# A change to a kernel

A Trainium2 kernel in raw Bass. Each change is traced through the code before it is run; then its result is given, and at the end why.

## The inputs

From the reference program:

~~~python
D_MODEL = 1024
BATCH = 1
SEQ = 256
DEPTH = 2
N_MIXERS = 4
F32 = jnp.float32
ROPE_THETA = 10000.0
DEEPNORM_ALPHA = (2.0 * DEPTH) ** 0.25
DEEPNORM_BETA = (8.0 * DEPTH) ** -0.25
LN_EPS = 1e-5
NEG_INF = -1e30
D_FF = ((8 * D_MODEL + 3 * 256 - 1) // (3 * 256)) * 256
RWKV_HEAD_DIM = 64
RWKV_HEADS = D_MODEL // RWKV_HEAD_DIM
RWKV_LORA_DECAY = 64
RWKV_LORA_ICLR = 64
RWKV_LORA_GATE = 128
RWKV_GN_EPS = 64e-5
GDN_HEAD_DIM = 128
GDN_HEADS = D_MODEL // GDN_HEAD_DIM
GDN_CONV = 4
GDN_CHUNK = 64
GDN_QKV = 3 * GDN_HEADS * GDN_HEAD_DIM
GDN_PROJ = 4 * GDN_HEADS * GDN_HEAD_DIM + 2 * GDN_HEADS
DIFF_HEADS = 8
DIFF_HEAD_DIM = D_MODEL // (2 * DIFF_HEADS)
ATTN_Q_BLOCK = 128
SWA_HEAD_DIM = 64
SWA_Q_HEADS = D_MODEL // SWA_HEAD_DIM
SWA_KV_HEADS = SWA_Q_HEADS // 8
SWA_WINDOW = 128
SWA_QKV = (SWA_Q_HEADS + 2 * SWA_KV_HEADS) * SWA_HEAD_DIM
N_META = 16
BLOCK = 128
SSD_HEADS = 8
SSD_HEAD_DIM = 64
SSD_D = SSD_HEADS * SSD_HEAD_DIM
SSD_GROUPS = 2
SSD_STATE = 64
def setup_inputs(seed=0):
    out = dict(first_inputs(seed))
    for name, value in second_inputs(seed + 1).items():
        if name != "x":
            out[name + "_2"] = value
    return out
def setup_inputs(seed=0):
    import zlib
    import numpy as np
    out = dict(_drawn_inputs(seed))
    spreads = {}
    factors = {'rwkv_w1': 8.0,
     'rwkv_w2': 8.0,
     'rwkv_a0': 5.752,
     'rwkv_k_k': 4.178,
     'rwkv_gn_g': 8.0,
     'rwkv_gn_b': 8.0,
     'gdn_norm_g': 8.0,
     'conv_b_2': 6.205,
     'd_skip_2': 8.0,
     'ssd_norm_g_2': 7.804,
     'fox_f_b_2': 27.984,
     'mla_q_norm_g_2': 8.0,
     'mla_kv_norm_g_2': 8.0}
    for name, (base, spread) in spreads.items():
        noise = np.random.default_rng([zlib.crc32(name.encode()), seed]).standard_normal(out[name].shape)
        drawn = base * np.exp(spread * noise) if base else spread * noise
        out[name] = jnp.asarray(drawn.astype(out[name].dtype))
    for name, factor in factors.items():
        out[name] = (out[name] * factor).astype(out[name].dtype)
    return out
~~~

## The kernel

This version passes the check below. Parts that the changes do not touch are left out, as marked.

~~~python
from contextlib import ExitStack
import numpy as np
import concourse.bass as bass
from concourse import mybir
ALU = mybir.AluOpType
ACT = mybir.ActivationFunctionType
F32 = mybir.dt.float32
F32R = mybir.dt.float32r
AX_X = mybir.AxisListType.X
P = 128
D = 1024
DT = D // P
# ... lines 13 to 21 left out
HIGHS = 3
# ... lines 23 to 28 left out
FIRST = 2
PROJECTION_PIECES = 3
PIECE_SLABS = 4
ADA_SLABS = len(PIECES) * PIECE_SLABS
# ... lines 33 to 91 left out
def low_by_vector_engine(q):
    n = max(i for i in range(len(STAGES)) if STAGE_AT[i] <= q)
    return STAGES[n] == "ffn" and HIGHS <= q - STAGE_AT[n] < HIGHS + FT
# ... lines 95 to 179 left out
class Counts:
    def __init__(self):
        self.sent, self.taken, self.last = {}, {}, None
    def sig(self, sem):
        self.sent[sem] = self.sent.get(sem, 0) + 1
        self.last = (sem, self.sent[sem])
        return sem
# ... lines 187 to 189 left out
def first_and_second_block(nc, stream, ada, params, consts, xin, cin, meta, out):
# ... lines 191 to 195 left out
    nv, na, ng = nc.vector, nc.scalar, nc.gpsimd
    with ExitStack() as ctx:
# ... lines 198 to 203 left out
        arena_at = high_at + 4 * HIGHS * BLOCKS * P
# ... lines 205 to 210 left out
        high = over("high", [P, HIGHS, BLOCKS, P], F32R, high_at)
        ada_ring = over("ada_ring", [P, HIGHS, 2, D], F32, high_at)
# ... lines 213 to 219 left out
        cond = sb("cond", [P, DT])
        one = sb("one", [P, 1])
        acc = sb("acc", [P, 2, D])
# ... lines 223 to 241 left out
        ada_loaded = [sem(f"ada_loaded{n}") for n in range(HIGHS)]
        ada_used, first_piece, later_piece = sem("ada_used"), sem("first_piece"), sem("later_piece")
        piece_summed, ada_scaled = sem("piece_summed"), sem("ada_scaled")
# ... lines 245 to 250 left out
        vstep, astep, pool_step = sem("vector_step"), sem("scalar_step"), sem("pool_step")
# ... lines 252 to 292 left out
        def x_sums(half, T):
            return acc[:, 0, TALL * half:TALL * half + T]
        def square_sums(T):
            return acc[:, 1, 0:T]
# ... lines 297 to 343 left out
        spare = ada_ring.rearrange("p a b f -> p (a b f)")
# ... lines 345 to 377 left out
        def _(sp):
            slabs = -(-len(M) // BLOCKS)
            def ada_slab(a):
                if a >= HIGHS:
                    sp.wait_ge(ada_used, a - HIGHS + 1)
                sp.dma_start(ada_ring[:, a % HIGHS], ada[a]).then_inc(ada_loaded[a % HIGHS], 16)
            def slab(s):
# ... lines 385 to 387 left out
            sp.dma_start(cond[:, :], cin).then_inc(cond_loaded, 16)
            for a in range(HIGHS):
# ... lines 390 to 392 left out
            for a in range(HIGHS, FIRST * PIECE_SLABS):
                ada_slab(a)
            slab(0)
            sp.dma_start(con[:, 0:CC["_late"]], consts[:, 0:CC["_late"]]).then_inc(consts_loaded, 16)
            sp.dma_start(masks, consts[:, CC["_n"]:CC["_all"]]).then_inc(masks_loaded, 16)
            for s in range(1, RING):
                slab(s)
            for s in range(RING, PROJ_SLABS + RING):
                slab(s)
                if s - RING < PROJECTION_PIECES * PIECE_SLABS:
                    ada_slab(FIRST * PIECE_SLABS + s - RING)
            for a in range((FIRST + PROJECTION_PIECES) * PIECE_SLABS, ADA_SLABS):
# ... lines 405 to 407 left out
            for s in range(PROJ_SLABS + RING, slabs):
                slab(s)
# ... lines 410 to 415 left out
        def _(eng):
# ... lines 417 to 453 left out
            def split_block(key):
# ... lines 455 to 468 left out
                return high[:, q % HIGHS, n % BLOCKS, :], ring_low[:, s % RING, n % BLOCKS, :]
# ... lines 470 to 611 left out
            def sum_piece(n, b, ready):
                eng.wait_ge(ready, pe.nth(ready))
                eng.wait_ge(*freed(b))
                for f in range(DT):
                    m = mm(bank[b][:, f:f + 1], acc[:, n % 2, P * f:P * f + P], one[:, :], True, True, hold=f == 7)
                    if f == 7:
                        m.then_inc(piece_summed, 1)
                prev[b] = "vector"
            def stream_slab(a):
                q = a % PIECE_SLABS
                if a == (FIRST + PROJECTION_PIECES) * PIECE_SLABS:
                    eng.wait_ge(conds_ready, 1)
                eng.wait_ge(ada_loaded[a % HIGHS], 16 * (a // HIGHS + 1))
                if q == 0:
                    eng.wait_ge(*freed(6))
                for k in range(2):
                    for h in range(2):
                        o = 64 * k + 32 * h
                        m = mm(bank[6][o:o + 32, 0:512], CONDS[:, 2 * q + k], ada_ring[:, a % HIGHS, k, 512 * h:512 * h + 512],
                               q == 0, q == PIECE_SLABS - 1, hold=k and h)
                        if k and h:
                            m.then_inc(ada_used, 1)
            def sum_rows(n):
                eng.wait_ge(rows_ready, pe.nth(rows_ready))
                eng.wait_ge(*freed(7))
                for f in range(DT):
                    m = mm(bank[7][:, f:f + 1], acc[:, n % 2, P * (f % 4):P * (f % 4) + P], cm("own_half", 1, f // 4), True,
                           True, hold=f == 7)
                    if f == 7:
                        m.then_inc(piece_summed, 1)
                prev[6], prev[7] = None, "vector"
            for n in range(FIRST):
                sum_piece(n, n, first_piece)
# ... lines 645 to 687 left out
            sum_piece(FIRST, 6, later_piece)
# ... lines 689 to 695 left out
            sum_piece(FIRST + 1, 7, later_piece)
            sum_piece(FIRST + 2, 6, later_piece)
# ... lines 698 to 704 left out
            for q in range(PIECE_SLABS):
                stream_slab(PIECE_SLABS * (FIRST + PROJECTION_PIECES) + q)
            eng.wait_ge(a2p, pe.nth(a2p))
            sum_rows(FIRST + PROJECTION_PIECES)
# ... lines 709 to 759 left out
                    if l < 5:
                        for cc in range(2):
                            rows = half_rows(cc)
                            mm(bank[b][rows, P * u:P * u + 64], XR[rows, g, u // 2, u % 2, 1], ZR[rows, g, u], True, True)
                    for cc in range(2):
                        rows = half_rows(cc)
                        last = u == 3 and cc
                        m = mm(bank[b][rows, P * u + 64:P * u + P], ZR[rows, g, u], XR[rows, g, u // 2, u % 2, 1], True,
                               True, hold=last)
                        if last:
                            m.then_inc(told(b, "vector"), 1)
            def solve_sides(g):
                for tau in range(2):
                    b = FACTOR_BANKS[g][tau]
                    eng.wait_ge(*freed(b))
                    for e in range(2):
                        for cc in range(2):
                            rows = half_rows(cc)
                            last = e and cc
                            m = mm(bank[b][rows, 64 * e:64 * e + 64], GRAM[rows, g, e, tau, 1, 0:64],
                                   TOKENS[g][rows, tau, 0, half_rows(e)], True, True, hold=last)
                            if last:
                                m.then_inc(told(b, "scalar"), 1)
            def solve(g):
                for tau in range(2):
                    b = FACTOR_BANKS[g][tau]
                    eng.wait_ge(sides_ready, pe.nth(sides_ready))
                    for e in range(2):
                        for cc in range(2):
                            rows = half_rows(cc)
                            last = e and cc
                            m = mm(bank[b][rows, P * e:P * e + P], XR[rows, g, e, tau, 1], SIDES[g][rows, tau, e], True,
                                   True, hold=last)
                            if last:
                                m.then_inc(told(b, "scalar"), 1)
            def chunk_results(g):
                eng.wait_ge(solved_ready, pe.nth(solved_ready, 2))
                for b in CHUNK_BANKS[g]:
                    eng.wait_ge(*freed(b))
                T_, S_ = TOKENS[g], SOLVED[g]
                four = [(e, cc) for cc in range(2) for e in range(2)]
                for tau in range(2):
                    o = P * tau
                    to = lambda e, cc, at: bank[CHUNK_BANKS[g][cc]][half_rows(e), at:at + 64]
                    gram = lambda e, cc, src: GRAM[half_rows(cc), g, e, tau, src, 64:P]
                    for e, cc in four:
                        mm(to(e, cc, o), S_[half_rows(cc), tau, e, 0:64], gram(e, cc, 0), True, True)
                    for e, cc in four:
                        mm(to(e, cc, o + 64), S_[half_rows(cc), tau, e, 64:P], gram(e, cc, 0), True, False)
                    for e, cc in four:
                        last = tau and e and cc
                        m = mm(to(e, cc, o + 64), T_[half_rows(cc), tau, 0, half_rows(e)], gram(e, cc, 1), False, True,
                               hold=last)
                        if last:
                            m.then_inc(full["vector"][CHUNK_BANKS[g][1]], 1)
                    states = [(e, cc) for e, cc in four if 2 * tau + cc < 3]
                    for e, cc in states:
                        mm(to(e, cc, 256 + o), T_[half_rows(cc), tau, 2, half_rows(e)], S_[half_rows(cc), tau, e, 64:P],
                           True, False)
                    for e, cc in states:
                        mm(to(e, cc, 256 + o), T_[half_rows(cc), tau, 1, half_rows(e)],
                           T_[half_rows(cc), tau, 0, half_rows(e)], False, True)
                    for e, cc in states:
                        if tau or cc:
                            last = tau and e
                            m = mm(to(e, cc, 320 + o), S_[half_rows(cc), tau, e, 0:64],
                                   T_[half_rows(cc), tau, 2, half_rows(e)], True, True, hold=last)
                            if last:
                                m.then_inc(full["vector"][CHUNK_BANKS[g][0]], 1)
                for b in CHUNK_BANKS[g]:
                    prev[b] = "scalar"
            for i in range(DT // 2):
                if i in (0, 2):
                    eng.wait_ge(v2p, pe.nth(v2p))
                for g in range(2):
# ... lines 835 to 841 stand in the diff
                    for g in range(2):
# ... lines 843 to 851 stand in the diff
                    solve_sides(g)
                for g in range(2):
                    solve(g)
                for g in range(2):
                    chunk_results(g)
            def bonus_spread(q, b):
                eng.wait_ge(*freed(b))
                for e in range(2):
                    m = mm(bank[b][:, SEQ * e:SEQ * e + SEQ], cm("hselT", P, P * (2 * q + e)), small[:, 1, 0:SEQ],
                           True, True, hold=e)
                m.then_inc(closing(b, "vector"), 1)
            def less_mean(q):
                eng.wait_ge(v2p, pe.nth(v2p))
                for e in range(2):
                    m = mm(bank[q][:, SEQ * e:SEQ * e + SEQ], mask64("less_head_mean", P), tl(5, 2 * q + e), True, True, hold=e)
                m.then_inc(told(q, "scalar"), 1)
                prev[q] = "vector"
            def variance(q):
                b = 4 + q % 2
                eng.wait_ge(head_squared, pe.nth(head_squared))
                eng.wait_ge(*freed(b))
                for e in range(2):
                    m = mm(bank[b][:, SEQ * e:SEQ * e + SEQ], HEAD_MEAN, tl(3, 2 * q + e), True, True, hold=e)
                m.then_inc(closing(b, "scalar"), 1)
            prev[4] = None
            for c in (1, 2):
                eng.wait_ge(state_ready, pe.nth(state_ready))
                stream_slab(PIECE_SLABS * (len(PIECES) - 2) + c - 1)
                eng.wait_ge(*freed(c))
                for j in range(DT):
                    for e in range(2):
                        rows = half_rows(e)
                        last = j == 7 and e
                        m = mm(bank[c][rows, 64 * j:64 * j + 64], arena[rows, 9, j, 64 * (c - 1):64 * c],
                               arena[rows, (3, 4)[c - 1], j, 0:64], True, True, hold=last)
                        if last:
                            m.then_inc(closing(c, "vector"), 1)
                bonus_spread(2 * c - 2, (4, 7)[c - 1])
                bonus_spread(2 * c - 1, (5, 3)[c - 1])
            eng.wait_ge(state_ready, pe.nth(state_ready))
            stream_slab(PIECE_SLABS * (len(PIECES) - 1) - 2)
            stream_slab(PIECE_SLABS * (len(PIECES) - 1) - 1)
            for j in range(DT):
                b = B4[j % 4]
                eng.wait_ge(*freed(b))
                if j >= 4:
                    eng.wait_ge(v2p, pe.nth(v2p))
                for c in (1, 2, 3):
                    for e in range(2):
                        rows = half_rows(e)
                        last = c == 3 and e
                        m = mm(bank[b][rows, 64 * c:64 * c + 64], arena[rows, (3, 4, 6)[c - 1], j, 0:64],
                               tl(7, j)[rows, 64 * c:64 * c + 64], True, True, hold=last)
                        if last:
                            m.then_inc(told(b, "vector"), 1)
            for q in range(4):
                less_mean(q)
            variance(0)
            variance(1)
            sum_rows(len(PIECES) - 2)
            variance(2)
            variance(3)
            for q in range(PIECE_SLABS):
                stream_slab(PIECE_SLABS * (len(PIECES) - 1) + q)
            sum_rows(len(PIECES) - 1)
            eng.wait_ge(late_loaded, 16)
            out_projection("rwkv_out", 0, 8, lambda k: tl(5, k), SEQ, in_pairs=v2p)
            norm(SEQ)
            ffn("ffn_in", "ffn_in", "ffn_out", 0, SEQ, FT)
            norm(SEQ)
            first_four("gdn", [("gdn_in", 0, n) for n in range(4)], SEQ, [told(b, "vector") for b in B4])
            prev[0:4] = ["conv"] * 4
            eng.wait_ge(*freed(4))
            eng.wait_ge(*freed(5))
            w_high, w_low = split_block(("gdn_ba", 0, 0, 0))
# ... lines 927 to 1264 left out
        def _(eng):
# ... lines 1266 to 1289 left out
            def weights_high(q):
                s = HL[q]
                eng.wait_ge(slab_loaded[s % RING], 16 * (s // RING + 1))
                if q >= HIGHS:
                    eng.wait_ge(slab_used, HL[q - HIGHS] + 1)
                act(high[:, q % HIGHS], ring[:, s % RING], ACT.Copy).then_inc(a.sig(high_ready), 1)
            def scaled(a_slab):
                at = a_slab % HIGHS
                eng.wait_ge(ada_loaded[at], 16 * (a_slab // HIGHS + 1))
                for half in range(2):
                    k = 2 * (a_slab % PIECE_SLABS) + half
                    piece = a_slab // PIECE_SLABS
                    to = ada_ring[:, at, half] if k else acc[:, piece % 2]
                    if k == 0:
                        eng.wait_ge(piece_summed, piece - 1)
                    act(to, ada_ring[:, at, half], ACT.Copy, scale=cond[:, k:k + 1]).then_inc(a.sig(ada_scaled), 1)
            def piece_rows(n):
                eng.wait_ge(ada_used, PIECE_SLABS * (n + 1))
                eng.wait_ge(piece_summed, n - 1)
                act(acc[:, n % 2, 0:512], bank[6][:, :], ACT.Copy).then_inc(a.sig(rows_ready), 1)
# ... lines 1310 to 1354 left out
                    b = banks[n % len(banks)]
                    eng.wait_ge(full_for_scalar[b], a.nth(full_for_scalar[b]))
                    act(dst(n), bank[b][:, 0:T], func, **{k: v(n) for k, v in kw.items()}).then_inc(a.sig(last if last and n == n_tiles - 1 else free["scalar"][b]), 1)
            eng.wait_ge(cond_loaded, 16)
            act(cond[:, :], cond[:, :], ACT.Silu).then_inc(a.sig(cond_ready), 1)
            eng.wait_ge(inputs_loaded, 48)
            B4 = [0, 1, 2, 3]
            copies(8, B4, lambda n: tl(4, n))
            eng.wait_ge(full_for_scalar[4], a.nth(full_for_scalar[4]))
            act(small[0:64, 0, 0:SEQ], bank[4][0:64, 0:SEQ], ACT.Tanh).then_inc(a.sig(a2p), 1)
            eng.wait_ge(full_for_scalar[5], a.nth(full_for_scalar[5]))
            act(small[64:128, 0, 0:SEQ], bank[5][64:128, 0:SEQ], ACT.Copy).then_inc(a.sig(a2p), 1)
            for n in range(8):
                for half, dst in ((0, 5), (1, 6)):
                    b = 2 * (n % 2) + half
                    eng.wait_ge(full_for_scalar[b], a.nth(full_for_scalar[b]))
                    act(tl(dst, n), bank[b][:, 0:SEQ], ACT.Sigmoid, bias=pc("a0" if half else "w0", n)).then_inc(a.sig(free["scalar"][b]), 1)
            def key_square(q):
                if q > 1:
                    eng.wait_ge(key_normed, q - 1)
                act(KEY_TEMP[q % 2], KEYS[q], ACT.Square).then_inc(a.sig(key_squared), 1)
            def key_scale(q):
                b, x = (5, 7)[q % 2], KEY_TEMP[q % 2]
                eng.wait_ge(full_for_scalar[b], a.nth(full_for_scalar[b]))
                act(x, bank[b][:, :].rearrange("p (n f) -> p n f", n=2), ACT.Ln, scale=64.0,
                    bias=cols[:, 61:62]).then_inc(a.sig(free["scalar"][b]), 1)
                eng.wait_ge(*a.last)
                act(x, x, ACT.Exp, scale=-0.5).then_inc(a.sig(key_scaled), 1)
            na.preload_act_table_set("natural_log_exp_and_others")
            eng.wait_ge(v2a, a.nth(v2a))
            key_square(0)
            key_square(1)
            for n in range(8):
                b = B4[n % 4]
                eng.wait_ge(full_for_scalar[b], a.nth(full_for_scalar[b]))
                act(tl(7, n), bank[b][:, 0:SEQ], ACT.Copy).then_inc(a.sig(free["scalar"][b]), 1)
                scaled(FIRST * PIECE_SLABS + n)
                if n in (2, 3):
                    key_scale(n - 2)
                if n == 4:
                    key_square(2)
                    key_square(3)
                if n in (5, 6):
                    key_scale(n - 3)
            for n in range(8):
                b = B4[n % 4]
                eng.wait_ge(full_for_scalar[b], a.nth(full_for_scalar[b]))
                act(tl(8, n), bank[b][:, 0:SEQ], ACT.Copy).then_inc(a.sig(free["scalar"][b]), 1)
                if n % 2:
                    scaled((FIRST + 2) * PIECE_SLABS + n // 2)
            eng.wait_ge(full_for_scalar[4], a.nth(full_for_scalar[4]))
            act(small[:, 1, 0:SEQ], bank[4][:, 0:SEQ], ACT.Sigmoid).then_inc(a.sig(a2p), 1)
            copies(8, B4, lambda n: tl(US, n, SEQ, META), last=a2v)
            eng.wait_ge(full_for_scalar[5], a.nth(full_for_scalar[5]))
            act(small[0:16, 1, 0:SEQ], bank[5][0:16, 0:SEQ], ACT.Copy).then_inc(a.sig(a2p), 1)
            def decay_powers(h):
                x = lambda i: arena[:, i, 4 * h:4 * h + 4, 0:SEQ]
                eng.wait_ge(v2a, a.nth(v2a))
                reads_decayed = a.last
                act(x(5), x(5), ACT.Exp, scale=-DECAY_SCALE).then_inc(a.sig(a2v), 1)
                if h == 0:
                    eng.wait_ge(*reads_decayed)
                act(x(9), x(9), ACT.Exp, scale=DECAY_SCALE).then_inc(a.sig(a2v), 1)
            eng.wait_ge(v2a, a.nth(v2a))
            act(slot(3)[:, :, 0:SEQ], slot(9)[:, :, 0:SEQ], ACT.Exp, scale=-DECAY_SCALE).then_inc(a.sig(a2v), 1)
            decay_powers(0)
            piece_rows(FIRST + PROJECTION_PIECES)
            for i in range(DT // 2):
                for g in range(2):
                    for tau in range(2):
                        b = 4 + tau
                        eng.wait_ge(full_for_scalar[b], a.nth(full_for_scalar[b]))
                        act(TOKENS[g][:, tau], bank[b][:, 0:384].rearrange("p (n f) -> p n f", n=3), ACT.Copy).then_inc(a.sig(astep), 1)
                        act(SIDES[g][:, tau, :, 0:64], bank[b][:, 384:512].rearrange("p (n f) -> p n f", n=2), ACT.Copy).then_inc(a.sig(free["scalar"][b]), 1)
                for g in range(2):
                    eng.wait_ge(full_for_scalar[g], a.nth(full_for_scalar[g]))
# ... lines 1431 to 1437 stand in the diff
                        eng.wait_ge(full_for_scalar[b], a.nth(full_for_scalar[b]))
                        act(SIDES[g][:, tau, :, 64:P], bank[b][:, 0:P].rearrange("p (n f) -> p n f", n=2), ACT.Copy).then_inc(a.sig(sides_ready), 1)
                for g in range(2):
                    for tau in range(2):
                        b = FACTOR_BANKS[g][tau]
                        eng.wait_ge(full_for_scalar[b], a.nth(full_for_scalar[b]))
                        act(SOLVED[g][:, tau], bank[b][:, 0:256].rearrange("p (n f) -> p n f", n=2), ACT.Copy).then_inc(a.sig(solved_ready), 1)
                for g in range(2):
                    for cc in (1, 0):
                        b, j = CHUNK_BANKS[g][cc], 2 * i + g
                        eng.wait_ge(chunk_added, a.nth(chunk_added))
                        halves = lambda s: tl(s, j).rearrange("p (c h f) -> p c h f", c=2, h=2)[:, :, cc]
                        act(halves(5), bank[b][:, 0:256].rearrange("p (c q f) -> p c q f", c=2, q=2)[:, :, 1], ACT.Copy).then_inc(a.sig(astep), 1)
                        if cc:
                            act(tl(2, j)[:, 64:P], bank[b][:, 256:320], ACT.Copy).then_inc(a.sig(free["scalar"][b]), 1)
                        else:
                            act(halves(2), bank[b][:, 256:512].rearrange("p (c h f) -> p c h f", c=2, h=2)[:, :, 0], ACT.Copy).then_inc(a.sig(a2v if j == DT - 1 else free["scalar"][b]), 1)
            piece_rows(len(PIECES) - 2)
            na.preload_act_table_set("natural_log_exp_and_others")
            heads = lambda q: arena[:, 3, 2 * q:2 * q + 2, 0:SEQ]
            in_bank = lambda b: bank[b][:, :].rearrange("p (n f) -> p n f", n=2)
            for q in range(4):
                eng.wait_ge(full_for_scalar[q], a.nth(full_for_scalar[q]))
                act(heads(q), in_bank(q), ACT.Square).then_inc(a.sig(head_squared), 1)
            for q in range(4):
                b = 4 + q % 2
                eng.wait_ge(full_for_scalar[b], a.nth(full_for_scalar[b]))
                act(heads(q), in_bank(b), ACT.Ln, bias=cols[:, 60:61]).then_inc(a.sig(free["scalar"][b]), 1)
                eng.wait_ge(*a.last)
                act(heads(q), heads(q), ACT.Exp, scale=-0.5).then_inc(a.sig(head_scaled), 1)
            piece_rows(len(PIECES) - 1)
            norm(SEQ, next_highs(0)), norm_out(0, SEQ)
            ffn(0, SEQ)
            norm(SEQ, next_highs(1)), norm_out(1, SEQ), bases(1, SEQ)
            rows8 = lambda n, T=SEQ, r=8: arena[0:r, 9, n, 0:T]
            def soft(r, T, alog, b, b_abs):
                act(bank[b_abs][0:r, 0:T], bank[b][0:r, 0:T], ACT.Abs).then_inc(a.sig(astep), 1)
                eng.wait_ge(*a.last)
                act(cols[0:r, 48:49], pc(alog, rows=r), ACT.Exp).then_inc(a.sig(astep), 1)
                act(bank[b_abs][0:r, 0:T], bank[b_abs][0:r, 0:T], ACT.Exp, scale=-1.0).then_inc(a.sig(a2v), 1)
            for n in range(24):
                b = n % 4
                if n == 3:
                    eng.wait_ge(full_for_scalar[4], a.nth(full_for_scalar[4]))
                    act(rows8(0), bank[4][0:8, 0:SEQ], ACT.Sigmoid).then_inc(a.sig(astep), 1)
                    eng.wait_ge(full_for_scalar[5], a.nth(full_for_scalar[5]))
                    act(bank[5][0:8, 0:SEQ], bank[5][0:8, 0:SEQ], ACT.Identity, bias=pc("gdn_dtb", rows=8)).then_inc(a.sig(astep), 1)
                    eng.wait_ge(*a.last)
                    soft(8, SEQ, "gdn_alog", 5, 4)
                eng.wait_ge(conv_done[b], a.nth(conv_done[b]))
                act(tl((2, 4, 5)[n // 8], n % 8), XX[:, b].rearrange("p a f -> p (a f)"), ACT.Silu).then_inc(a.sig(conv_taken), 1)
                if n % 2 == 0:
                    weights_high(STAGE_AT[1] + HIGHS + n // 2)
            na.preload_act_table_set("natural_log_exp_and_others")
            for c in range(4):
                t = slice(64 * c, 64 * c + 64)
                act(rows8(5)[:, t], rows8(4)[:, t], ACT.Exp, scale=-1.0,
                    bias=rows8(4)[:, 64 * c + 63:64 * c + 64]).then_inc(a.sig(a2p if c == 3 else astep), 1)
            eng.wait_ge(*a.last)
            act(slot(8)[:, :, 0:SEQ], slot(2)[:, :, 0:SEQ], ACT.Square).then_inc(a.sig(head_squared), 1)
            def pair_scales(slot_, q, b, scale, guard, t0=0):
                x = arena[:, slot_, 2 * q:2 * q + 2, t0:t0 + SEQ]
                eng.wait_ge(full_for_scalar[b], a.nth(full_for_scalar[b]))
                act(x, in_bank(b), ACT.Ln, scale=scale, bias=guard).then_inc(a.sig(free["scalar"][b]), 1)
                eng.wait_ge(*a.last)
                act(x, x, ACT.Exp, scale=-0.5).then_inc(a.sig(head_scaled), 1)
            def query_and_key_scales(i):
                pair_scales((8, 3)[i // 4], i % 4, 5 + i % 3, (float(P), 1.0)[i // 4], cols[:, (57, 61)[i // 4]:(58, 62)[i // 4]])
            for n in range(24, 32):
                b = n % 4
                eng.wait_ge(full_for_scalar[b], a.nth(full_for_scalar[b]))
                act(tl(6, n - 24), bank[b][:, 0:SEQ], ACT.Copy).then_inc(a.sig(free["scalar"][b]), 1)
                if n % 2 == 0 and HIGHS + n // 2 < STAGE_SLABS["gdn"]:
                    weights_high(STAGE_AT[1] + HIGHS + n // 2)
                if n == 24:
                    act(slot(3)[:, :, 0:SEQ], slot(4)[:, :, 0:SEQ], ACT.Square).then_inc(a.sig(head_squared), 1)
# ... lines 1514 to 1565 left out
            def mixer(l):
                for n in range(6):
# ... lines 1568 to 1576 left out
                    if n % 2 == 0:
                        weights_high(STAGE_AT[4 + 3 * l] + HIGHS + n // 2)
                for n in range(13):
# ... lines 1580 to 1591 left out
                    if n % 2 == 0 and HIGHS + (n + 6) // 2 < STAGE_SLABS["mixer"]:
                        weights_high(STAGE_AT[4 + 3 * l] + HIGHS + (n + 6) // 2)
# ... lines 1594 to 1666 left out
        def _(eng):
# ... lines 1668 to 1670 left out
            def residual(T, coef=None, scale=1.0):
# ... lines 1672 to 1682 left out
                for j in range(DT):
# ... lines 1684 to 1705 left out
                    if j >= 4:
                        eng.wait_ge(resid_ready, v.sent[resid_ready])
# ... lines 1708 to 1761 left out
            def weights_low(q):
                eng.wait_ge(high_ready, q + 1)
                nv.tensor_tensor(ring_low[:, HL[q] % RING], ring[:, HL[q] % RING], high[:, q % HIGHS].bitcast(F32),
                                 ALU.subtract).then_inc(low_by_vector, 1)
            def ffn(n, T):
                q0 = STAGE_AT[n]
                weights_low(q0 + HIGHS)
                for f in range(FT):
# ... lines 1770 to 1782 left out
                    if f < FT - 1:
                        weights_low(q0 + HIGHS + 1 + f)
            def modulation(n, b):
                i, q = PIECES[n]
                at = slice(8 * q, 8 * q + 8)
                eng.wait_ge(piece_summed, n + 1)
# ... lines 1789 to 1802 left out
            nv.tensor_copy(CONDS[:, :, 0], cond[:, :]).then_inc(v.sig(conds_ready), 1)
            for n in range(FIRST):
                for k in range(DT):
                    a = PIECE_SLABS * n + k // 2
                    w_k = ada_ring[:, a % HIGHS, k % 2]
                    if k % 2 == 0:
                        eng.wait_ge(ada_loaded[a % HIGHS], 16 * (a // HIGHS + 1))
                    if k == 0:
                        nv.tensor_scalar(acc[:, n], w_k, cond[:, 0:1], None, ALU.mult).then_inc(v.sig(vstep), 1)
                    else:
                        eng.wait_ge(*v.last)
                        nv.scalar_tensor_tensor(out=acc[:, n], in0=w_k, scalar=cond[:, k:k + 1], in1=acc[:, n],
                                                op0=ALU.mult, op1=ALU.add).then_inc(v.sig(ada_used if k % 2 else vstep), 1)
                eng.wait_ge(*v.last)
                nv.tensor_copy(acc[:, n, 0:1], acc[:, n, 0:1]).then_inc(v.sig(first_piece), 1)
# ... lines 1818 to 1825 left out
            for n in range(FIRST):
# ... lines 1827 to 1862 left out
            modulation(FIRST, 6)
# ... lines 1864 to 1900 left out
            modulation(FIRST + 1, 7)
            modulation(FIRST + 2, 6)
# ... lines 1903 to 1954 left out
            modulation(FIRST + PROJECTION_PIECES, 7)
            for i in range(DT // 2):
# ... lines 1957 to 1973 left out
                modulation(FIRST + PROJECTION_PIECES + 1 + i, 7)
# ... lines 1975 to 1996 left out
            eng.wait_ge(free["vector"][3], v.sent[free["vector"][3]])
# ... lines 1998 to 2007 left out
            scaled = {}
            for q in range(5):
                if q < 4:
# ... lines 2011 to 2013 left out
                    scaled[q] = v.last
                if q:
                    eng.wait_ge(*scaled[q - 1])
# ... lines 2017 to 2292 left out
                weighted(2)
                ssd_out(l, 1)
                masked(2)
                weighted(3)
                masked(3)
                finish(0)
                finish(1)
                ssd_out(l, 2)
                ssd_out(l, 3)
                finish(2)
                finish(3)
                masked(4)
                masked(5)
                for g, b in enumerate(SSD_SUM_BANKS):
                    eng.wait_ge(full_for_vector[b], v.nth(full_for_vector[b]))
                    nv.tensor_scalar(small[:, g, 0:T], bank[b][:, 0:T], 1.0 / 256, EPS_LN, ALU.mult, ALU.add).then_inc(v.sig(free["vector"][b]), 1)
                nv.memset(cols[:, 59:60], 0.0).then_inc(v.sig(v2a), 1)
                finish(4)
                finish(5)
                masked(6)
                masked(7)
                eng.wait_ge(a2v, v.nth(a2v))
                for j in range(4):
                    nv.scalar_tensor_tensor(out=tl(US, j, T), in0=tl(US, j, T), scalar=pc(f"ssd_g{l}", j),
                                                 in1=small[:, j // 2, 0:T], op0=ALU.mult, op1=ALU.mult).then_inc(v.sig(v2p if j == 3 else vstep), 1)
                finish(6)
                finish(7)
            def ssd_out(l, j):
                b = 6 + j % 2
                eng.wait_ge(full_for_vector[b], v.nth(full_for_vector[b]))
                nv.scalar_tensor_tensor(out=tl(US, j, T), in0=tl(2, j, T), scalar=pc(f"dskip{l}", j), in1=bank[b][:, 0:T],
                                             op0=ALU.mult, op1=ALU.add).then_inc(v.sig(free["vector"][b]), 1)
                eng.wait_ge(*v.last)
                nv.tensor_tensor(tl(US, j, T), tl(US, j, T), tl(3, j, T), ALU.mult).then_inc(v.sig(v2a if j == 3 else vstep), 1)
            for l in range(DEPTH):
                ffn(3 + 3 * l, T)
                residual(T, scale=0.5)
                norm(4 + 3 * l, T)
                mixer(l)
                Tm = after_mixer(l)
                residual(Tm)
                norm(5 + 3 * l, Tm)
                ffn(5 + 3 * l, Tm)
                residual(Tm, scale=0.5)
                norm(6 + 3 * l, Tm)
        @block.gpsimd
        def _(eng):
            g = Counts()
            g.sent[ada_used] = FIRST * PIECE_SLABS
            def rest(out, whole, part, signal):
                ng.tensor_tensor(out, whole, part, ALU.subtract).then_inc(signal, 1)
            def weights_low(q):
                eng.wait_ge(high_ready, q + 1)
                rest(ring_low[:, HL[q] % RING], ring[:, HL[q] % RING], high[:, q % HIGHS].bitcast(F32), low_by_gpsimd)
            def base_sums(T):
                t0 = xview(T)
                eng.wait_ge(base_ready, g.nth(base_ready))
                for half, js in ((0, (1, 2, 3)), (1, (5, 6))):
                    s_ = x_sums(half, T)
                    for j in js:
                        if j > 4 * half + 1:
                            eng.wait_ge(*g.last)
                        first = tl(XAS, 4 * half, T, t0) if j == 4 * half + 1 else s_
                        ng.tensor_tensor(s_, first, tl(XAS, j, T, t0), ALU.add).then_inc(g.sig(sums_ready if j == 6 else pool_step), 1)
            def stage(n, T, To):
                q0 = STAGE_AT[n]
                weights_low(q0)
                weights_low(q0 + 1)
                eng.wait_ge(input_low, g.nth(input_low, DT))
                weights_low(q0 + 2)
                base_sums(To)
                if STAGES[n] == "ffn":
                    for f in range(FT):
                        eng.wait_ge(hidden_ready, g.nth(hidden_ready))
                        rest(hidden_rest(f, T), tl(6 + f // DT, f % DT, T), hidden_high(f, T).bitcast(F32), hidden_low)
                for q in range(q0 + HIGHS, STAGE_AT[n + 1]):
                    if not low_by_vector_engine(q):
                        weights_low(q)
            eng.wait_ge(ada_used, FIRST * PIECE_SLABS)
            for n in range(FIRST, FIRST + PROJECTION_PIECES):
                for k in range(DT):
                    a = PIECE_SLABS * n + k // 2
                    w_k = ada_ring[:, a % HIGHS, k % 2]
                    eng.wait_ge(ada_scaled, g.nth(ada_scaled))
                    if k:
                        if k > 1:
                            eng.wait_ge(*g.last)
# ... lines 2380 to 2385 stand in the diff
                if n == 3:
                    eng.wait_ge(a2g, 1)
                    rest(input_parts["low"][:, :, 0:META], arena[:, US, :, 0:META],
                         input_parts["ffn"][:, :, 0:META].bitcast(F32), meta_low)
                stage(n, stage_tokens(n), stage_tokens(min(n + 1, len(STAGES) - 1)) if STAGES[n] == "mixer" else stage_tokens(n))
def _pack_stream(x):
    def padded(a, rows=P, width=P):
        full = np.zeros((rows, width), np.float32)
        full[: a.shape[0], : a.shape[1]] = a
        return full
    rk = x["rwkv_w_rkv"][0]
    gin = x["gdn_w_in"][0]
    dense = {
        ("rwkv_r", 0): rk[0], ("rwkv_k", 0): rk[1], ("rwkv_v", 0): rk[2],
        ("w1a1", 0): np.concatenate([x["rwkv_w1"][0], x["rwkv_a1"][0]], 1),
        ("w2a2", 0): np.concatenate([x["rwkv_w2"][0], x["rwkv_a2"][0]], 0),
        ("g1", 0): x["rwkv_g1"][0], ("g2", 0): x["rwkv_g2"][0], ("rwkv_out", 0): x["rwkv_w_out"][0],
        ("gdn_in", 0): gin[:, : 4 * D], ("gdn_out", 0): x["gdn_w_out"][0],
        ("gdn_ba", 0): np.concatenate([gin[P * k:P * k + P, 4 * D:] for k in range(8)], 1),
    }
    for i in range(DEPTH):
        dense["ffn_in", i], dense["ffn_out", i] = x["ffn_w_in"][i], x["ffn_w_out"][i]
        for f in (1, 2):
            dense[f"gate{f}", i] = x[f"ffn{f}_w_gate_2"][i]
            dense[f"up{f}", i] = x[f"ffn{f}_w_up_2"][i]
            dense[f"down{f}", i] = x[f"ffn{f}_w_down_2"][i]
        wi = x["w_in_2"][i]
        z, xbc, dt_, fq, fk, fv, f_, cq, ckv, kr = np.split(wi, np.cumsum([512, 768, 8, 256, 256, 256, 4, 256, 128]), 1)
        dense["mix_in", i] = np.concatenate([xbc, z, fq, fk, fv, cq, ckv], 1)
        dtf = np.concatenate([dt_, f_], 1)
        dense["dtf", i] = padded(np.concatenate([dtf[P * k:P * k + P] for k in range(8)], 1))
        swapped = np.concatenate([kr[:, 16:], kr[:, :16]], 1)
        dense["kr", i] = np.concatenate([np.tile(kr, (1, 4)), np.tile(swapped, (1, 4))], 1)
        uq = x["mla_w_uq_2"][i].reshape(256, 4, 96)
        rope = uq[:, :, 64:]
        dense["uq", i] = np.concatenate(
            [uq[:, :, :64].reshape(256, 256), rope.reshape(256, P),
             np.concatenate([rope[:, :, 16:], rope[:, :, :16]], 2).reshape(256, P)], 1)
        ukv = x["mla_w_ukv_2"][i].reshape(P, 4, 128)
        dense["ukv", i] = np.concatenate([ukv[:, :, :64].reshape(P, 256), ukv[:, :, 64:].reshape(P, 256)], 1)
        dense["mix_out", i] = x["w_out_2"][i]
    m = manifest()
    out = np.zeros((-(-len(m) // BLOCKS), P, BLOCKS, P), np.float32)
    for at, (name, layer, n, k) in enumerate(m):
        if name == "pad":
            continue
        out[at // BLOCKS, :, at % BLOCKS] = dense[name, layer][P * k:P * k + P, P * n:P * n + P]
    return out
def _pack_ada(x):
    out = np.empty((ADA_SLABS, P, 2, D), np.float32)
    for n, (i, q) in enumerate(PIECES):
        piece = x["ada_w"][i][:, D * q:D * q + D].reshape(PIECE_SLABS, 2, P, D)
        out[PIECE_SLABS * n:PIECE_SLABS * (n + 1)] = piece.transpose(0, 2, 1, 3)
    return out
def _pack_params(x):
    cols = param_columns()
    out = np.zeros((P, cols["_n"]), np.float32)
    def put(name, a, width=1):
        a = np.asarray(a).reshape(-1)
        if a.size >= P:
            a = a.reshape(-1, P).T
            out[:, cols[name]:cols[name] + a.shape[1]] = a
        else:
            out[: a.size, cols[name]] = a
    for i in range(DEPTH):
        put(f"ada_b{i}", x["ada_b"][i])
        for s in range(2):
            put(f"ln_g{i}{s}", x["ln_g"][i, s])
            put(f"ln_b{i}{s}", x["ln_b"][i, s])
    put("mu", x["rwkv_mu"][0])
    for n in ("w0", "a0", "k_k", "k_a", "r_k", "gn_g", "gn_b"):
        put(n, x["rwkv_" + n][0])
    put("gdn_conv", x["gdn_conv"][0])
    put("gdn_norm", x["gdn_norm_g"][0])
    put("gdn_alog", x["gdn_a_log"][0])
# ... lines 2461 to 2494 left out
~~~

## The check

Each version is built for the chip and then run in the instruction-level simulator with its race detector on. The run must end, and the outputs must be finite and agree with the reference within bounds. A version can fail by a data race, a semaphore race, a deadlock, NaN or inf, wrong values, a read of memory that it has not written, or a refusal by the build. The simulator fills memory that was never written with NaN and refuses most reads of bytes that still belong to an earlier tile.

## Change 1, to the kernel above

~~~diff
--- before.py
+++ after.py
@@ -835,7 +835,6 @@
                     grams(g, 2 * i + g)
                 for g in range(2):
                     turn_tokens(g, 2 * i + g)
-                slab = PIECE_SLABS * (FIRST + PROJECTION_PIECES + 1 + i)
                 for g in range(2):
                     turn_unit(g)
                 for l in range(1, 6):
@@ -843,9 +842,7 @@
                         middle(g, l)
                     for g in range(2):
                         merged(g, l)
-                    if l < 5:
-                        stream_slab(slab + l - 1)
-                sum_rows(FIRST + PROJECTION_PIECES + 1 + i)
+                sum_piece(FIRST + PROJECTION_PIECES + 1 + i, 7, later_piece)
                 for g in range(2):
                     eng.wait_ge(inverse_step[g], pe.nth(inverse_step[g]))
                 for g in range(2):
@@ -1431,7 +1428,6 @@
                     act(XR[:, g, :, :, 0], bank[g][:, 0:256].rearrange("p (e c f) -> p e c f", e=2, c=2), ACT.Copy).then_inc(a.sig(turned_ready[g]), 1)
                 if i == 0:
                     decay_powers(1)
-                piece_rows(FIRST + PROJECTION_PIECES + 1 + i)
                 for g in range(2):
                     for tau in range(2):
                         b = FACTOR_BANKS[g][tau]
@@ -2380,6 +2376,23 @@
                         ng.tensor_tensor(acc[:, n % 2], acc[:, n % 2], w_k, ALU.add).then_inc(g.sig(ada_used if k % 2 else pool_step), 1)
                 eng.wait_ge(*g.last)
                 ng.tensor_copy(acc[:, n % 2, 0:1], acc[:, n % 2, 0:1]).then_inc(later_piece, 1)
+            g.sent[ada_used] += PIECE_SLABS
+            for n in range(FIRST + PROJECTION_PIECES + 1, FIRST + PROJECTION_PIECES + 1 + DT // 2):
+                for k in range(DT):
+                    a = PIECE_SLABS * n + k // 2
+                    w_k = ada_ring[:, a % HIGHS, k % 2]
+                    if k % 2 == 0:
+                        eng.wait_ge(ada_loaded[a % HIGHS], 16 * (a // HIGHS + 1))
+                    if k == 0:
+                        eng.wait_ge(piece_summed, n - 1)
+                        eng.wait_ge(ada_used, PIECE_SLABS * n)
+                        ng.tensor_scalar(acc[:, n % 2], w_k, cond[:, 0:1], None, ALU.mult).then_inc(g.sig(pool_step), 1)
+                    else:
+                        eng.wait_ge(*g.last)
+                        ng.scalar_tensor_tensor(out=acc[:, n % 2], in0=w_k, scalar=cond[:, k:k + 1], in1=acc[:, n % 2],
+                                                op0=ALU.mult, op1=ALU.add).then_inc(g.sig(ada_used if k % 2 else pool_step), 1)
+                eng.wait_ge(*g.last)
+                ng.tensor_copy(acc[:, n % 2, 0:1], acc[:, n % 2, 0:1]).then_inc(later_piece, 1)
             eng.wait_ge(piece_summed, len(PIECES))
             base_sums(SEQ)
             for n in range(len(STAGES)):
~~~

### Trace

1. Hunks in order.
   - PE, `slab = ...` removed: the index base of the streamed slabs, 24 + 4i.
   - PE, `stream_slab(slab + l - 1)` and `sum_rows(6 + i)` become `sum_piece(6 + i, 7, later_piece)`: banks 6 and 7, `acc`, `ada_used`, `rows_ready`, `piece_summed`.
   - ScalarE, `piece_rows(6 + i)` removed: bank 6 to `acc`, `rows_ready`.
   - GpSimd, new loop over pieces 6 to 9: `ada_ring`, `cond`, `acc`, with `ada_loaded`, `ada_used`, `piece_summed`, `pool_step`, `later_piece`.

2. Piece numbering. `FIRST` = 2 and `PROJECTION_PIECES` = 3, so pieces 0–1 belong to VectorE, 2–4 to ScalarE with GpSimd, and 5 to PE. The new range is 6 to 9, since `DT // 2` = 4. VectorE calls `modulation(FIRST + PROJECTION_PIECES + 1 + i, 7)`, which is also 6 to 9 in bank 7. The unchanged streams at `len(PIECES) - 2` and `- 1` follow. With 48 slabs these are pieces 10 and 11; the `PIECES` line itself is left out, but the unchanged code already joins 6 + i to those two.

3. Does `g.sent[ada_used]` agree with the semaphore? It starts at 8, and the first GpSimd loop signals on odd k, 4 times for each of 3 pieces: 20. The new `g.sent[ada_used] += PIECE_SLABS` gives 24, which stands for PE's four increments in piece 5. Piece 6 signals 25 to 28, piece 7 reaches 32, piece 9 reaches 40. Piece 10's `piece_rows` wants 4·11 = 44: 40 plus PE's four. The counts agree.

4. Can different engines' increments of `ada_used` meet one wait? GpSimd waits `ada_used, PIECE_SLABS * n` = 24 at n = 6, before its own first new increment, so PE's 21 to 24 come first. At the other end PE's slab 40 increments after `sum_piece(9, 7, later_piece)`, which waits for the copy that follows increment 40. That copy is held by `eng.wait_ge(*g.last)`, here (`ada_used`, 40). The increments are in one chain, so no wait can be met by the wrong one.

5. The ring. `a % HIGHS` has three slots. Slab 24 uses slot 0 and waits 16·(24//3+1) = 144. Slab 31 uses slot 1 and waits 176; slab 39 uses slot 0 and waits 224. SP sends slab a after `ada_used` ≥ a − 2, so slab 27 needs 25, which follows the k = 1 read of slab 24. The k = 0 read ended earlier, since k = 1 waits `g.last`. An overwrite therefore follows both reads. The next load of a slot cannot fill the current wait, because it needs the present slab used. The body at 405–407 is left out, but its range and `ada_slab`'s wait remain.

6. `acc` reuse. Piece 6 writes `acc[:, 0]` after `piece_summed` ≥ 5, which covers PE's read of piece 4. Piece 7 writes `acc[:, 1]` after 6, which covers PE's read of piece 5 and, through it, ScalarE's write of those rows. Piece 8 needs 7, the sum of piece 6. Piece 9 needs 8. ScalarE's piece 10 writes `acc[:, 0, 0:512]` after `piece_summed` ≥ 9, when piece 8 has been read. `base_sums` waits for `len(PIECES)`. Both directions are ordered.

7. Is GpSimd's own chain safe? The Trainium skill, on the GPSIMD engine, warns that consecutive Pool instructions are not a barrier between Q7 cores. Here each k > 0 waits on the preceding step's signal, and the final copy does also. Even values use `pool_step`, odd ones `ada_used`, and `g.last` names whichever came last. PE waits `later_piece`, incremented on that copy. Counts 4 to 7 follow the three earlier ones, on both sides. Closed.

8. Who wrote `cond` before GpSimd reads it? ScalarE applies Silu in place and signals `cond_ready`. GpSimd has no direct wait in the printed lines. It waits `ada_used` ≥ 8 before its first loop; those eight increments came from VectorE instructions that take `cond[:, k:k + 1]` as scalar. VectorE's opening wait is left out, but its reads need the final `cond`. GpSimd is then ordered behind ScalarE through VectorE. No later write to `cond` is printed.

9. `rows_ready` and the removed waits. ScalarE now signals it for pieces 5, 10 and 11, and PE takes it in the same three `sum_rows`; `pe.nth` stays paired. The removed PE wait also put PE behind ScalarE's earlier `TOKENS` copies, which signal only `astep`. Does `solve_sides` then read `TOKENS` unordered? The later `turned_ready[g]` marks XR's copy, after all `TOKENS` copies in ScalarE's strict FIFO queue. Its wait should stand in `middle`, whose lines are left out; XR is what the iteration works on, so a wait is required there by its own read. On ScalarE, the removed waits preceded the `SIDES[..., 64:P]` copy, which waits `full_for_scalar[b]` from `solve_sides`, later in PE order. No gap is shown.

10. PSUM. Bank 6 is no longer written by pieces 6 to 9. `sum_rows(5)` leaves `prev[6] = None` after ScalarE's read, and piece 10 opens it with q == 0. Bank 7 was taken through `freed(7)` by `sum_rows` and is now taken through `freed(7)` by `sum_piece`, with `prev[7] = "vector"` in both. `sum_piece` writes eight columns, each a complete one-matmul group, and VectorE reads them only after `piece_summed` ≥ n + 1. No bank conflict.

11. Values. `sum_rows` summed rows through `own_half`; the new `acc` holds for each partition the sum over k of `cond` times the weights. `sum_piece` contracts 128 partitions with `one`, and column f takes `acc[:, P * f:P * f + P]`. That is the form used for piece 3 in bank 7, so `modulation` gets the same layout. Arithmetic is fp32; the difference is in rounding order.

12. A cycle? PE at i = 0 waits for piece 6. GpSimd needs `ada_used` 24, `piece_summed` 5 and slabs 24–27; PE gave the first two before this loop, and SP depends on `ada_used`. At i = 3 GpSimd's piece 9 needs `piece_summed` 8, that is pieces 0–7, all before PE's wait for 9. Afterwards `piece_summed, len(PIECES)` is reached without further GpSimd work. No cycle.

13. Legality. Operands are fp32 in SBUF, 128 partitions, 1024 elements; the scalar is [128, 1]. GpSimd touches no PSUM. `tensor_scalar` and `scalar_tensor_tensor` are new on this engine in the printed lines; before, for pieces 2 to 4, ScalarE did the multiply and GpSimd the adds. Is the fused form accepted there? The Trainium skill does not say. No printed line refuses it, and none settles it. This is the one open item.

14. Forecast. Semaphore counts, ring reuse and `acc` buffering form complete chains. The riskiest new access is GpSimd's write of `acc[:, n % 2]`, closed by `eng.wait_ge(piece_summed, n - 1)`. The leading residual risk is a build refusal of `ng.scalar_tensor_tensor`, ahead of a lost ordering in left-out `middle`. A pass is the likelier result.

Verdict before the run: it passes the check (chance of passing: 62 in 100).

### Result

The version was refused by the build.

~~~text
ValueError: I-23312: Engine Pool is invalid for TensorScalarPtr instruction. Must be DVE. A scalar_tensor_tensor runs only on the Vector engine (DVE), and the compiler refuses the program. Use nc.vector.scalar_tensor_tensor
  line 2504, in kernel: first_and_second_block(nc, *args, out)
  line 2334, in first_and_second_block: @block.gpsimd
  line 2392, in _: ng.scalar_tensor_tensor(out=acc[:, n % 2], in0=w_k, scalar=cond[:, k:k + 1], in1=acc[:, n % 2],
~~~

## Trying a fix

Step 13 left open what I-23312 now refuses: `ng.scalar_tensor_tensor` at line 2392, an instruction for DVE only. No other printed `ng` line uses it. The repair must split it into `tensor_scalar` and `tensor_tensor`, with a wait between, so the pieces stay on GpSimd.

~~~diff
--- before.py
+++ after.py
@@ -2390,6 +2390,7 @@
                     else:
                         eng.wait_ge(*g.last)
-                        ng.scalar_tensor_tensor(out=acc[:, n % 2], in0=w_k, scalar=cond[:, k:k + 1], in1=acc[:, n % 2],
-                                                op0=ALU.mult, op1=ALU.add).then_inc(g.sig(ada_used if k % 2 else pool_step), 1)
+                        ng.tensor_scalar(w_k, w_k, cond[:, k:k + 1], None, ALU.mult).then_inc(g.sig(pool_step), 1)
+                        eng.wait_ge(*g.last)
+                        ng.tensor_tensor(acc[:, n % 2], acc[:, n % 2], w_k, ALU.add).then_inc(g.sig(ada_used if k % 2 else pool_step), 1)
                 eng.wait_ge(*g.last)
                 ng.tensor_copy(acc[:, n % 2, 0:1], acc[:, n % 2, 0:1]).then_inc(later_piece, 1)
~~~

The `tensor_scalar` of k = 0 was emitted before line 2392 without a refusal, and the `tensor_tensor` form already stands in the first GpSimd loop. The product goes into the loaded slot, which SP overwrites only after the add's `ada_used`; those counts are unchanged, and no space is added. The new risk is a fault that the refusal hid, most likely the `TOKENS` order that rested on the removed `rows_ready` waits. A pass is likelier. Chance of passing: 77 in 100.

The patched version passed the check.

The run confirms the build and the check, not a chip, where this was not run. The patch cures the refusal and keeps pieces 6 to 9 on GpSimd; it gives up the fused step, 28 times. "The repair must split it" into two GpSimd instructions is too strong: `scaled` shows ScalarE multiplying for pieces 2 to 4. The forecast's `TOKENS` risk guessed at the left-out `middle`; no race was reported.

## Why change 1 failed

The deciding rule comes from the message: the fused multiply-add runs on the Vector engine alone. Before the change, PE did the multiplying and summing of pieces 6 to 9 in `stream_slab`, and for pieces 2 to 4 ScalarE multiplied while GpSimd ran only `tensor_tensor` adds and a `tensor_copy`. No printed line asked GpSimd for the fused form.

On a chip. The build refuses this version, so no program exists and nothing reaches a chip.

The trace in hindsight. Step 13 reached the right line and asked the right question: "Is the fused form accepted there?" It left the question open, and step 14 still called a pass "the likelier result". An open question about legality was weighed as if it leaned towards acceptance.

The printed code held a hint, though not proof. Every other printed `scalar_tensor_tensor` is an `nv` call, while the printed GpSimd arithmetic was `tensor_tensor` with ADD or subtract plus `tensor_copy`. Step 13 grouped `tensor_scalar` with the fused form, but the two differ: the patched version uses `tensor_scalar` on GpSimd and passed.

Step 9 orders the `TOKENS` copies before PE's read through a wait on `turned_ready[g]` that it expects in `middle`; those lines are left out, so the printed code neither confirms nor refutes that step. Step 13 was therefore wrong to call the fused form "the one open item": this order was open too, and step 14 names it as a risk. The patched version also lacks that `rows_ready` wait, and the race detector did not report a race there. The recounted slab, slot and semaphore numbers of steps 3 to 6 hold.

To carry over. When a change moves arithmetic to another engine, check that each exact instruction form is allowed on that engine before tracing its semaphores: here `scalar_tensor_tensor` belongs to the Vector engine only, while a plain `tensor_tensor` add builds on GpSimd.
